# A change to a kernel

A Trainium2 kernel in raw Bass. Each change is traced through the code before it is run; then its result is given, and at the end why.

## The inputs

From the reference program:

~~~python
D_MODEL = 1024
BATCH = 1
SEQ = 256
DEPTH = 2
HEAD_DIM = 64
MOBA_HEADS = 4
DIFF_HEADS = 4
DSA_HEADS = 4
DIFF_V_DIM = 2 * HEAD_DIM
IDX_HEADS = 8
IDX_DIM = 64
MOBA_BLOCK = 256
MOBA_TOPK = 3
DSA_TOPK_MAX = 256
ROPE_THETA = 10000.0
EPS = 1e-6
Q_BLOCK = 128
MOBA_Q_CHUNK = 32
D_FF = -(-8 * D_MODEL // (3 * 256)) * 256
MOBA_W = MOBA_HEADS * HEAD_DIM
DIFF_QK_W = DIFF_HEADS * 2 * HEAD_DIM
DIFF_V_W = DIFF_HEADS * DIFF_V_DIM
DSA_W = DSA_HEADS * HEAD_DIM
IDX_Q_W = IDX_HEADS * IDX_DIM
MIX_W = MOBA_W + DIFF_V_W + DSA_W
IN_COLS = 3 * MOBA_W + 2 * DIFF_QK_W + DIFF_V_W + 3 * DSA_W + IDX_Q_W + IDX_DIM + IDX_HEADS
DEPTH_2 = 1
NEG_INF = -1e30
FORCE_SCORE = 1e4
N_BRANCH = 3
GMLP_WIDTH = 1024
GMLP_GROUPS = 4
GMLP_GROUP_DIM = GMLP_WIDTH // GMLP_GROUPS
GMLP_CHUNK = 128
NSA_HEADS = 16
NSA_KV_GROUPS = 4
NSA_HEAD_DIM = 64
NSA_HPG = NSA_HEADS // NSA_KV_GROUPS
NSA_Q_WIDTH = NSA_HEADS * NSA_HEAD_DIM
NSA_KV_WIDTH = NSA_KV_GROUPS * NSA_HEAD_DIM
CMP_BLOCK = 32
def setup_inputs(seed=0):
    out = dict(first_inputs(seed))
    for name, value in second_inputs(seed + 1).items():
        if name != "x":
            out[name + "_2"] = value
    return out
def setup_inputs(seed=0):
    import zlib
    import numpy as np
    out = dict(_drawn_inputs(seed))
    spreads = {}
    factors = {'gmlp_ln_g_2': 5.362,
     'gmlp_ln_b_2': 5.463,
     'nsa_pe_k_2': 64.0,
     'nsa_pe_v_2': 4.14,
     'rnn_ba_2': 8.0,
     'rnn_bx_2': 3.636,
     'gmlp_bs_2': 3.2,
     'nsa_wk1_2': 3.962,
     'nsa_wk2_2': 3.897}
    for name, (base, spread) in spreads.items():
        noise = np.random.default_rng([zlib.crc32(name.encode()), seed]).standard_normal(out[name].shape)
        drawn = base * np.exp(spread * noise) if base else spread * noise
        out[name] = __import__('jax').numpy.asarray(drawn.astype(out[name].dtype))
    for name, factor in factors.items():
        out[name] = (out[name] * factor).astype(out[name].dtype)
    return out
~~~

## The kernel

This version passes the check below. Parts that the changes do not touch are left out, as marked.

~~~python
from contextlib import ExitStack
import numpy as np
import concourse.bass as bass
from concourse import mybir
F32 = mybir.dt.float32
F32R = mybir.dt.float32r
ALU = mybir.AluOpType
ACT = mybir.ActivationFunctionType
AX = mybir.AxisListType
P = 128
SEQ = 256
RT = SEQ // P
D = 1024
KT = D // P
LAYERS = 2
HD = 64
# ... lines 17 to 20 left out
COLS = 512
UNIT = COLS
SLOT = 4 * UNIT
RING = 3
TOPK = 64
# ... lines 26 to 38 stand in the diff
HALVES = 10
Q2, KC2, VC2, KS2, VS2, KW2, VW2, G2, U2 = 0, 1024, 1280, 1536, 1792, 2048, 2304, 2560, 2608
GATES = 48
V_CUTS = {4: (0, 308), 8: (308, 666), 9: (666, 1024)}
# ... lines 43 to 55 left out
        self.sem, self.n = sem, 0
# ... lines 57 to 59 left out
    def wait(self, eng):
        eng.wait_ge(self.sem, self.n)
def AP_of(base, offset, pattern):
    return bass.AP(base.tensor, base.offset + offset, [list(base.ap[0])] + pattern)
def block_one_and_two(nc, t):
    ctx = ExitStack()
    with ctx:
        def sb(name, shape, dt=F32):
            return ctx.enter_context(nc.sbuf_tensor(name, shape, dt))
        def sem(name):
            return ctx.enter_context(nc.semaphore(name))
# ... lines 71 to 74 left out
        hT = [sb(f"hT_{s}", [P, KT, SEQ], F32R) for s in ("hi", "lo")]
        mixT = [sb(f"mixT_{s}", [P, KT, SEQ], F32R) for s in ("hi", "lo")]
        ffT = [sb(f"ffT_{s}", [P, 2, SEQ], F32R) for s in ("hi", "lo")]
# ... lines 78 to 80 left out
        probs = sb("probs", [P, 3, COLS])
        probsT = sb("probsT", [P, 3, COLS])
        scr = sb("scr", [P, 2, COLS])
        sqr = sb("sqr", [P, COLS])
        gain = sb("gain", [P, D])
        ident = sb("ident", [P, P])
# ... lines 87 to 89 left out
        rope_c = sb("rope_c", [P, RT, HD])
        rope_s = sb("rope_s", [P, RT, HD])
        gain_c = sb("gain_c", [P, RT, 6, HD])
        gain_s = sb("gain_s", [P, RT, 6, HD])
        hgain = headsT[:, T_MK:T_IK, :].rearrange("p a b -> p (a b)")[:, 0:6 * HD].rearrange("p (n d) -> p n d", d=HD)
# ... lines 95 to 103 left out
        par = small[:, 416:416 + 68]
# ... lines 105 to 118 left out
        lam = sb("lam", [P, 4])
        eps = sb("eps", [P, 1])
        ssq = sb("ssq", [P, 16])
        rs_q = sb("rs_q", [P, RT])
        rs_half = sb("rs_half", [P, RT])
        nmax = sb("nmax", [P, 8])
        sums = sb("sums", [P, 2, 8])
        inv = sb("inv", [P, 8])
        hss = sb("hss", [P, RT, 8])
# ... lines 128 to 141 stand in the diff
        gain_loaded = sem("gain_loaded")
        gain_free = sem("gain_free")
        rope_loaded = sem("rope_loaded")
        par_loaded = sem("par_loaded")
        sq_ready = sem("sq_ready")
        rs_ready = sem("rs_ready")
# ... lines 148 to 154 left out
        squares = sem("squares")
# ... lines 156 to 162 stand in the diff
        idx_ready = sem("idx_ready")
# ... lines 164 to 167 left out
        exped = sem("exped")
        pT_ready = sem("pT_ready")
        pT_act = sem("pT_act")
        pT_dve = sem("pT_dve")
        pv_ready = sem("pv_ready")
        o_done = sem("o_done")
        lam_sum = sem("lam_sum")
# ... lines 175 to 180 stand in the diff
        ff_turned = sem("ff_turned")
# ... lines 182 to 254 left out
        def scr_ik(r):
            return scr[:, r, 0:P]
        def free_at(t, i):
            return t * RING + i + 1
        def done_at(t, i):
            return t * RING + i + RING + 1
        def chunk2(b, j):
            return CHUNKS2 + j if b == 30 else ORDER2.index((b, j))
        def width2(b):
            if b not in V_CUTS:
                return COLS
            lo, hi = V_CUTS[b]
# ... lines 267 to 270 left out
        def _(eng):
            def load(t0, i, src):
                n, j = src.shape[1], i % RING
                eng.wait_ge(lo_ready, free_at(t0, i))
                eng.dma_start(raw[j][:, 0:n], src).then_inc(raw_loaded[j], 16)
# ... lines 276 to 293 left out
            def layer_parameters(l):
                for dst, name in ((hgain, "head_gains"), (lamp, "diff_lambda"), (sub_g[:, :], "diff_subln_g"),
                                  (lam_c[:, :], "lam_init")):
                    eng.dma_start(dst, t[name][l].partition_broadcast(P)).then_inc(par_loaded, 16)
            load_first(0, 0, t["w1_groups"][0, 0])
# ... lines 299 to 310 stand in the diff
                    if g == 0:
                        eng.wait_ge(prep, l * 6 + 6)
# ... lines 313 to 350 left out
        def _(eng):
# ... lines 352 to 361 left out
            eng.dma_start(rope_c[:, :, :], t["rope_c"]).then_inc(rope_loaded, 16)
# ... lines 363 to 371 stand in the diff
                    a, b = (gain[:, c:c + n * HD].rearrange("p (n d) -> p n d", d=HD) for c in (0, COLS))
# ... lines 373 to 387 left out
                    if last:
                        ins.then_inc(prep, 1)
# ... lines 390 to 404 stand in the diff
                                           IDX_HEADS ** -0.5, None, ALU.mult))
                pool.wait(eng)
                for r in range(RT):
                    ins = eng.tensor_copy(scr_ik(r).rearrange("p (a d) -> p a d", a=2),
                                          z[:, r, IK:IK + HD].unsqueeze(1).to_broadcast([P, 2, HD]))
                    if r:
# ... lines 411 to 426 stand in the diff
            for r in range(RT):
# ... lines 428 to 435 left out
            eng.wait_ge(par_loaded, 64 * (LAYERS + 1))
            eng.memset(headsT[:, T2_V:T2_V + 4, :], 0.0).then_inc(blank_ready, 1)
            eng.wait_ge(filled, F_SK + 1)
            eng.memset(scr[:, :, :], 0.0).then_inc(blank_ready, 1)
            eng.wait_ge(filled, F_WK + 1)
            eng.memset(probs[:, 0:2, :], 0.0).then_inc(blank_ready, 1)
# ... lines 442 to 448 left out
        def _(eng):
            def three(out, a, a_cols, j, w, start, stop, first=True, n=COLS):
                wh, wl = whi[j][:, w:w + n], wlo[j][:, w:w + n]
                hi, lo = (s[:, a, a_cols] for s in three.act)
# ... lines 453 to 455 left out
            def chunk(t0, i, k0, nk=4, n=COLS, bank_read=None, between=None):
# ... lines 457 to 514 left out
            def turn_heads(l, s, src, pairs):
                eng.wait_ge(prep, l * 6 + s + 1)
                if s > 0:
                    eng.wait_ge(heads_act, l * 6 + s)
                    eng.wait_ge(heads_dve, l * 5 + (1 if s < 3 else s - 1))
                for i in range(0, pairs, 2):
                    for q in range(min(2, pairs - i)):
                        for r in range(RT):
                            mm = eng.transpose(bank[6 + i // 2][:, (q * RT + r) * P:(q * RT + r + 1) * P],
                                               src(i + q, r), ident[:, :])
                    mm.then_inc(heads_turned, 1)
            def index_scores(l, u):
# ... lines 527 to 539 left out
            def attend_scores(A, q, k):
# ... lines 541 to 557 left out
            def attend_turn(A):
                for u in range(3):
                    eng.wait_ge(exped, 3 * A + (1 if u == 0 else 3))
                    for h in range(4):
                        if u == 0:
                            src = probs[:, 0, h * P:(h + 1) * P]
                        else:
                            c = (h // 2) * SEQ + (u - 1) * P
# ... lines 566 to 579 stand in the diff
                mm.then_inc(pv_ready, 1)
            def ffn(t0, i0, l, norm, bank_read, following=None):
                def gate_up(c):
# ... lines 583 to 591 left out
                    eng.wait_ge(lo_ready, done_at(t, i))
# ... lines 593 to 671 left out
            eng.sem_inc(used, RING)
            eng.sem_inc(pv_ready, 1)
# ... lines 674 to 735 stand in the diff
                chunk(t0, 19, 0, bank_read=lambda r: eng.wait_ge(out_added, l * 4 + 1 + r))
                turn_half(l * 3 + 2, 0)
                chunk(t0, 20, 4)
# ... lines 739 to 742 left out
            def product_chunk(b, j, between=None):
                bank_read = lambda r: eng.wait_ge(free[r], product(b) - (b == 8))
                chunk(T2, chunk2(b, j), 4 * j, 4, width2(b), bank_read, between)
            def channel_chunk(b, j):
# ... lines 747 to 750 left out
                eng.wait_ge(lo_ready, done_at(T2, i))
# ... lines 752 to 791 left out
            def group_values(i):
                c0 = (VS2, VW2)[i // 4] + (i % 4) * HD
# ... lines 794 to 957 left out
        def _(eng):
            def split_hi(t0, i, n=SLOT):
                j = i % RING
                eng.wait_ge(raw_loaded[j], 16 * (t0 + i // RING) + 16)
                eng.wait_ge(used, free_at(t0, i))
                eng.activation(whi[j][:, 0:n], raw[j][:, 0:n], ACT.Copy).then_inc(hi_ready, 1)
            def norm_stats():
# ... lines 965 to 969 left out
                eng.activation(ssq[:, 4:6], ssq[:, 2:4], ACT.Exp, scale=-0.5).then_inc(rs_ready, 1)
            def turned_hi_copy(i, dst, scale=1.0, halves=(0, 1), rows=(0, 1)):
                for h in halves:
                    for r in rows:
                        eng.wait_ge(turned, i * 4 + 2 * h + r + 1)
# ... lines 975 to 992 stand in the diff
                    eng.wait_ge(ssq_ready, l * 8 + n + 1)
                    act(eng.activation(ssq[:, 8:16], hss[:, r, :], ACT.Ln, bias=eps[:, 0:1], scale=1.0 / HD))
                    act.wait(eng)
                    eng.activation(hrs[:, r, :], ssq[:, 8:16], ACT.Exp, scale=-0.5).then_inc(hrs_ready, 1)
            def heads_copy(l, s):
                n = (0, 2, 3, 5, 7, 9)[s]
                eng.wait_ge(heads_turned, l * 11 + n + 1)
                t0 = (T_IQ, T_IK, T_DQ, T_DK, T_MQ, T_SQ)[s]
                m = 1 if s == 1 else 2
                eng.activation(headsT[:, t0:t0 + m, :], bank[6][:, 0:m * SEQ].rearrange("p (m c) -> p m c", m=m),
                               ACT.Copy).then_inc(heads_act, 1)
# ... lines 1004 to 1009 left out
            def attend_exp(A, par):
                eng.wait_ge(o_done, A + 1)
                for u in range(3):
# ... lines 1013 to 1015 left out
                    for h in heads:
# ... lines 1017 to 1020 left out
                        if h == heads[-1]:
                            ins.then_inc(exped, 1)
                        else:
                            act(ins)
            def attend_copy(A):
                for u in range(2):
# ... lines 1027 to 1032 stand in the diff
                act.wait(eng)
                eng.activation(dstat[:, 4:8], ssq[:, 6:10], ACT.Exp, scale=-0.5).then_inc(drs, 1)
            def ffn(t0, i0, l, norm, stats, more):
                def step(c, out=bank, first=False, last=False):
# ... lines 1037 to 1042 left out
                    for r in range(RT):
                        if r == 0:
                            eng.wait_ge(rs_ready, norm + 1)
# ... lines 1046 to 1071 left out
            eng.sem_inc(pT_act, 2)
            eng.preload_act_table_set(LN_EXP)
            split_hi(0, 0, 2 * UNIT)
            split_hi(0, 1, 2 * UNIT)
# ... lines 1076 to 1083 stand in the diff
                norm_stats()
# ... lines 1085 to 1127 stand in the diff
                turned_hi_copy(l * 3 + 2, hT, halves=(1,))
                ffn(t0, FFN1, l, 2 * l + 1, norm_stats, True)
                turned_hi_copy(l * 3 + 3, hT, halves=(0,))
            A = LAYERS * NGRP
            def hi2(b, j):
                split_hi(T2, chunk2(b, j), elements2(b))
            def whole(b, r):
                if r == 0:
                    eng.wait_ge(half_ready, half_of(b))
                else:
                    eng.wait_ge(used, done_at(T2, chunk2(b, 1)))
# ... lines 1139 to 1141 left out
            def take_v(b, r, c0=0):
                lo, hi = V_CUTS[b]
# ... lines 1144 to 1353 left out
        def _(eng):
            def split_lo(t0, i, n=SLOT):
                j = i % RING
                eng.wait_ge(hi_ready, t0 * RING + i + 1)
                eng.tensor_tensor(wlo[j][:, 0:n], raw[j][:, 0:n], whi[j][:, 0:n].bitcast(F32),
                                  ALU.subtract).then_inc(lo_ready, 1)
# ... lines 1360 to 1366 left out
            def turned_row_lo(r, h):
                eng.wait_ge(turned_hi, 40 + 2 * r + h + 1)
                cols = slice(r * P, (r + 1) * P)
                eng.tensor_tensor(hT[1][:, 4 * h:4 * h + 4, cols], bank[6 + h][:, :].rearrange("p (k c) -> p k c", k=4),
                                  hT[0][:, 4 * h:4 * h + 4, cols].bitcast(F32), ALU.subtract).then_inc(turned_lo, 1)
            def turned_lo_copy(i, dst, scale=None, halves=(0, 1), rows=(0, 1)):
                for h in halves:
                    for r in rows:
# ... lines 1375 to 1380 left out
                        if scale is None:
                            ins = eng.tensor_tensor(low, src, high, ALU.subtract)
                        else:
# ... lines 1384 to 1408 stand in the diff
                eng.wait_ge(lam_exp, l + 1)
                dve(eng.tensor_tensor(lam[:, 0:1], lam[:, 2:3], lam[:, 3:4], ALU.subtract))
# ... lines 1411 to 1416 stand in the diff
                    eng.wait_ge(squares, l * 8 + 2 * s + r + 1)
                    eng.tensor_reduce(hss[:, r, :], sqr[:, :].rearrange("p (n d) -> p n d", d=HD), AX.X,
                                      ALU.add).then_inc(ssq_ready, 1)
            def heads_copy(l, s):
                n = (0, None, 3, 5, 7, 9)[s]
                eng.wait_ge(heads_turned, l * 11 + n + 2)
                t0 = (T_IQ, None, T_DQ, T_DK, T_MQ, T_SQ)[s] + 2
                eng.tensor_copy(headsT[:, t0:t0 + 2, :], bank[7][:, :].rearrange("p (m c) -> p m c", m=2))\
                   .then_inc(heads_dve, 1)
# ... lines 1426 to 1442 left out
            def topk_rounds(a, b):
                if a == 0:
                    dve(eng.tensor_tensor(index[:, :], index[:, :], causal[:, :], ALU.add))
                    dve.wait(eng)
                for _ in range(a, b):
                    for r, part in enumerate((index[:, 0:P], index[:, P:3 * P])):
                        dve(eng.max(top8[:, r, :], part))
                    dve.wait(eng)
                    for r, part in enumerate((index[:, 0:P], index[:, P:3 * P])):
                        dve(eng.match_replace(part, top8[:, r, :], part, TAKEN))
                    dve.wait(eng)
            def topk_mask():
                dve(eng.tensor_scalar(chosen[:, :], index[:, :], TAKEN / 2, NEG, ALU.is_gt, ALU.mult))
                dve.wait(eng)
                dve(eng.tensor_tensor(chosen[:, :], chosen[:, :], causal[:, :], ALU.add))
                dve.wait(eng)
# ... lines 1459 to 1470 left out
            def attend_copy(A):
                eng.wait_ge(pT_ready, 3 * A + 3)
                eng.wait_ge(pv_ready, A + 1)
                eng.tensor_copy(probsT[:, 2, :], bank[4][:, :]).then_inc(pT_dve, 1)
            def attend_out(A, par, dst):
                eng.wait_ge(pv_ready, A + 2)
                dve(eng.reciprocal(inv[:, :], sums[:, par, :]))
                dve.wait(eng)
                for r in range(RT):
                    ins = eng.tensor_tensor(dst(r), bank[5][:, r * SEQ:(r + 1) * SEQ].rearrange("p (n d) -> p n d", d=HD),
                                            inv[:, 4 * r:4 * r + 4].unsqueeze(2).to_broadcast([P, 4, HD]), ALU.mult)
                    if r:
# ... lines 1483 to 1510 stand in the diff
                   .then_inc(dsq, 1)
            def diff_norm(l, i):
                W = 2 * HD
                a4 = scr[:, 0, :].rearrange("p (n d) -> p n d", d=W)
                dve(eng.tensor_tensor(a4, a4, sub_g[:, :].unsqueeze(1).to_broadcast([P, 4, W]), ALU.mult))
                dve.wait(eng)
                eng.wait_ge(drs, l * 2 + i + 1)
                dve(eng.tensor_tensor(mix[:, :, SEQ + 2 * i * W:SEQ + 2 * (i + 1) * W].rearrange("p r (n d) -> p r n d", d=W),
                                      scr[:, 0, :].rearrange("p (r n d) -> p r n d", r=2, d=W),
                                      dstat[:, 4:8].rearrange("p (r n) -> p r n", r=2).unsqueeze(3).to_broadcast([P, 2, 2, W]),
                                      ALU.mult))
                dve.wait(eng)
# ... lines 1523 to 1591 left out
            eng.sem_inc(lo_ready, RING)
            eng.sem_inc(pT_dve, 1)
            eng.sem_inc(o_done, 2)
# ... lines 1595 to 1600 left out
            eng.sem_inc(gain_free, 1)
            split_lo(0, 0, 2 * UNIT)
            split_lo(0, 1, 2 * UNIT)
            eng.wait_ge(rope_loaded, 32)
# ... lines 1605 to 1669 stand in the diff
                    else:
                        eng.wait_ge(used, done_at(t0, 18 + 2 * i))
                    part = x[:, r, i * COLS:(i + 1) * COLS]
                    eng.tensor_tensor(part, part, bank[r][:, :], ALU.add).then_inc(out_added, 1)
                    eng.wait_ge(out_added, l * 4 + 2 * i + r + 1)
# ... lines 1675 to 1681 stand in the diff
                split_lo(t0, FFN1 + 1)
                turned_lo_copy(l * 3 + 2, hT, halves=(1,))
                eng.wait_ge(rows_ready, 12 * l + 12)
                eng.sem_inc(gain_free, 1)
                ffn(t0, FFN1, l, 2 * l + 1, l * 3 + 3)
                eng.wait_ge(rows_ready, 12 * l + 16)
                eng.sem_inc(gain_free, 1)
# ... lines 1689 to 1691 left out
            def whole(b, r):
                if r == 0:
                    eng.wait_ge(half_ready, half_of(b))
                else:
                    eng.wait_ge(used, done_at(T2, chunk2(b, 1)))
# ... lines 1697 to 2074 left out
def rope_tables():
    inv = 1.0 / (np.float32(10000.0) ** (np.arange(0, HD, 2, dtype=np.float32) / HD))
# ... lines 2077 to 2093 left out
def layout(i):
    t = {}
    t["x"] = i["x"].reshape(SEQ, D)
# ... lines 2097 to 2109 stand in the diff
    for n, name in enumerate(("ff_first", "ff_loop", "ff_last")):
        t[name] = np.stack([f[n] for f in ff])
    again = lambda a: np.concatenate([a, a[-1:]])
# ... lines 2113 to 2127 left out
        return [half(gate, 0), half(w, 0), half(gate, 1), half(w, 1)]
# ... lines 2129 to 2135 stand in the diff
    comp = np.stack([i["nsa_wk1_2"][0].reshape(COMP_K, P, SEQ), i["nsa_wv1_2"][0].reshape(COMP_K, P, SEQ)], 2)
    t["w2_comp"] = comp.reshape(2, 2, 4, P, COLS).transpose(0, 1, 3, 2, 4).reshape(2, 2, P, 4 * COLS)
    wk2 = i["nsa_wk2_2"][0].reshape(2, P, HD).transpose(1, 0, 2)
    wk2 = np.concatenate([wk2, wk2], 2).reshape(P, 256)
# ... lines 2140 to 2163 left out
~~~

## The check

Each version is built for the chip and then run in the instruction-level simulator with its race detector on. The run must end, and the outputs must be finite and agree with the reference within bounds. A version can fail by a data race, a semaphore race, a deadlock, NaN or inf, wrong values, a read of memory that it has not written, or a refusal by the build. The simulator fills memory that was never written with NaN and refuses most reads of bytes that still belong to an earlier tile.

## Change 1, to the kernel above

~~~diff
--- before.py
+++ after.py
@@ -26,13 +26,14 @@
 IDX_HEADS = 8
 FF_STEP = 256
 FF_STEPS = DFF // FF_STEP
-IQ, IK, IW, DQ, DK, DV, MQ, MK, SQ, SK, MV, SV = (
-    0, 512, 576, 584, 1096, 1608, 2120, 2376, 2632, 2888, 3144, 3400)
+IQ, DQ, DK, MQ, MK, SQ, SK, IK, IW, DV, MV, SV = (
+    0, 512, 1024, 1536, 1792, 2048, 2304, 2560, 2624, 2632, 3144, 3400)
+PRODUCTS = ((IQ, 512), (IK, 368), (DQ, 512), (DK, 512), (MQ, 512), (SQ, 512), (IK + 368, 364), (IK + 732, 364))
+HEAD_PRODUCTS = (2, 3, 4, 5)
 HEAD_SETS = (DQ, DK, MQ, SQ)
 Z_COLS = 3656
 LN_EXP = "natural_log_exp_and_others"
 EXP_TANH = "exp_and_others"
-NARROW = 72
 T_IQ, T_SQ, T_SK, T_DQ, T_DK, T_MQ, T_MK, T_IK = 0, 4, 6, 8, 12, 16, 18, 20
 CHUNKS1 = 54
 FFN1 = 21
@@ -128,14 +129,14 @@
         hrs = sb("hrs", [P, RT, 8])
         top8 = sb("top8", [P, 2, 8])
         dstat = sb("dstat", [P, 8])
+        coef = sb("coef", [P, 4])
         bank = [ctx.enter_context(nc.psum_tensor(f"bank{i}", [P, COLS], F32)) for i in range(8)]
         raw_loaded = [sem(f"raw_loaded{j}") for j in range(RING)]
         hi_ready = sem("hi_ready")
         lo_ready = sem("lo_ready")
         used = sem("used")
         half_ready = sem("half_ready")
-        z_act = sem("z_act")
-        z_dve = sem("z_dve")
+        z_rows = [sem(f"z_rows{r}") for r in range(RT)]
         out_added = sem("out_added")
         const_ready = sem("const_ready")
         x_loaded = sem("x_loaded")
@@ -156,7 +157,6 @@
         ssq_ready = sem("ssq_ready")
         hrs_ready = sem("hrs_ready")
         prep = sem("prep")
-        tables_ready = sem("tables_ready")
         heads_turned = sem("heads_turned")
         heads_act = sem("heads_act")
         heads_dve = sem("heads_dve")
@@ -175,6 +175,7 @@
         lam_exp = sem("lam_exp")
         dsq = sem("dsq")
         drs = sem("drs")
+        blended = sem("blended")
         gu_ready = sem("gu_ready")
         silu_ready = sem("silu_ready")
         gu_free = sem("gu_free")
@@ -299,12 +300,10 @@
             layer_parameters(0)
             for l in range(LAYERS):
                 t0 = l * (CHUNKS1 // RING)
-                for g in range(1, 8):
+                for p in range(1, 8):
+                    src = t["w1_groups"][l, p - 1] if 1 < p < 6 else t[f"w1_values{0 if p == 1 else p - 5}"][l]
                     for j in range(2):
-                        if g == 1:
-                            load(t0, 2 * g + 1 + j, t["w1_narrow"][l, j])
-                        else:
-                            load(t0, 2 * g + 1 + j, t["w1_groups"][l, g - (g > 1), j])
+                        load(t0, 2 * p + 1 + j, src[j])
                 for g in range(2):
                     for j in range(2):
                         load(t0, 17 + 2 * g + j, t["w1_out"][l, g, j])
@@ -363,9 +362,20 @@
             eng.dma_start(rope_s[:, :, :], t["rope_s"]).then_inc(rope_loaded, 16)
             eng.wait_ge(rope_loaded, 32)
             for l in range(LAYERS):
-                def projected(i):
-                    eng.wait_ge(z_act, l * 8 + i + 1)
-                    eng.wait_ge(z_dve, l * 8 + i + 1)
+                def projected(p, r):
+                    eng.wait_ge(z_rows[r], l * 8 + p + 1)
+                def tables():
+                    h = HD // 2
+                    eng.wait_ge(par_loaded, 64 * l + 64)
+                    pool(eng.tensor_scalar(hgain[:, 0:3, :], hgain[:, 0:3, :], HD ** -0.5, None, ALU.mult))
+                    pool.wait(eng)
+                    for r in range(RT):
+                        pool(eng.tensor_tensor(gain_c[:, r], hgain[:, :, :],
+                                               rope_c[:, r, :].unsqueeze(1).to_broadcast([P, 6, HD]), ALU.mult))
+                        for a, b in ((0, h), (h, 0)):
+                            pool(eng.tensor_tensor(gain_s[:, r, :, a:a + h], hgain[:, :, b:b + h],
+                                                   rope_s[:, r, a:a + h].unsqueeze(1).to_broadcast([P, 6, h]), ALU.mult))
+                    pool.wait(eng)
                 def rotate(src, ct, st, n, scale=None, last=False):
                     h, m = HD // 2, len(ct)
                     w = n // m
@@ -390,15 +400,16 @@
                     else:
                         pool(ins)
                         pool.wait(eng)
+                tables()
                 eng.wait_ge(gain_free, 2 * l + 1)
-                projected(0)
-                for r in range(RT):
+                for r in range(RT):
+                    projected(0, r)
                     src = z[:, r, IQ:IQ + COLS].rearrange("p (n d) -> p n d", d=HD)
                     rotate(src, [rope_c[:, r, :]], [rope_s[:, r, :]], 8, last=(r == 1))
-                projected(1)
                 eng.wait_ge(prep, l * 6 + 1)
                 eng.wait_ge(lam_sum, l + 1)
                 for r in range(RT):
+                    projected(1, r)
                     src = z[:, r, IK:IK + HD].rearrange("p (n d) -> p n d", d=HD)
                     rotate(src, [rope_c[:, r, :]], [rope_s[:, r, :]], 1)
                     pool(eng.tensor_scalar(z[:, r, IW:IW + IDX_HEADS], z[:, r, IW:IW + IDX_HEADS],
@@ -411,16 +422,14 @@
                         ins.then_inc(prep, 1)
                     else:
                         pool(ins)
-                eng.wait_ge(tables_ready, l + 1)
-                for s, (c0, i, gains) in enumerate(zip(HEAD_SETS, (2, 3, 5, 6), ((1,), (4,), (0, 3), (2, 5)))):
-                    projected(i)
+                for s, (c0, p, gains) in enumerate(zip(HEAD_SETS, HEAD_PRODUCTS, ((1,), (4,), (0, 3), (2, 5)))):
+                    eng.wait_ge(prep, l * 6 + 2 + s)
                     for r in range(RT):
+                        projected(p, r)
                         src = z[:, r, c0:c0 + COLS].rearrange("p (n d) -> p n d", d=HD)
                         rotate(src, [gain_c[:, r, g, :] for g in gains], [gain_s[:, r, g, :] for g in gains], 8,
                                scale=(l * 8 + 2 * s + r + 1, hrs[:, r, :].unsqueeze(2).to_broadcast([P, 8, HD])),
                                last=(r == 1))
-                    if s < 3:
-                        eng.wait_ge(prep, l * 6 + 3 + s)
             eng.wait_ge(gain_free, 4)
             pool(eng.memset(index[:, 0:48], 0.0))
             pool.wait(eng)
@@ -566,14 +575,37 @@
                             src = probs[:, 1 + h % 2, c:c + P]
                         mm = eng.transpose(bank[2 + u][:, h * P:(h + 1) * P], src, ident[:, :])
                     mm.then_inc(pT_ready, 1)
+            def blend_turn(A, d):
+                eng.wait_ge(blended, 2 * d + 1)
+                for n in range(2):
+                    mm = eng.transpose(bank[2][:, n * P:(n + 1) * P], probs[:, 0, n * P:(n + 1) * P], ident[:, :])
+                eng.wait_ge(blended, 2 * d + 2)
+                for kt in range(2):
+                    for n in range(2):
+                        c = n * SEQ + kt * P
+                        out = bank[2][:, (2 + n) * P:(3 + n) * P] if kt == 0 else bank[3][:, n * P:(n + 1) * P]
+                        mm = eng.transpose(out, probs[:, 1, c:c + P], ident[:, :])
+                    mm.then_inc(pT_ready, 2 - kt)
+            def blend_values(A, c0):
+                eng.wait_ge(pT_act, 2 * A + 4)
+                eng.wait_ge(pT_dve, A + 2)
+                eng.wait_ge(o_done, A + 2)
+                for r in range(RT):
+                    for n in range(2):
+                        v = c0 + n * P
+                        for kt in range(r + 1):
+                            b = 2 * (r + kt) + n
+                            mm = eng.matmul(bank[5][:, (2 * r + n) * P:(2 * r + n + 1) * P],
+                                            lhsT=probsT[:, b // 4, b % 4 * P:(b % 4 + 1) * P],
+                                            rhs=z[:, kt, v:v + P], start=(kt == 0), stop=(kt == r))
+                mm.then_inc(pv_ready, 1)
             def attend_values(A, v, dv):
                 eng.wait_ge(pT_act, 2 * A + 4)
                 eng.wait_ge(pT_dve, A + 2)
                 eng.wait_ge(o_done, A + 2)
                 for r in range(RT):
                     for h in range(4):
-                        out = bank[5][:, (4 * r + h) * dv:(4 * r + h + 1) * dv] if dv == HD else \
-                            bank[5 + r][:, h * dv:(h + 1) * dv]
+                        out = bank[5][:, (4 * r + h) * dv:(4 * r + h + 1) * dv]
                         for kt in range(r + 1):
                             mm = eng.matmul(out, lhsT=probsT[:, r + kt, h * P:(h + 1) * P], rhs=v(kt, h),
                                             start=(kt == 0), stop=(kt == r))
@@ -674,62 +706,61 @@
             turn_half(0, 0)
             for l in range(LAYERS):
                 t0, A = l * (CHUNKS1 // RING), l * NGRP
-                def project(i, jj, between=None):
-                    def bank_read(r):
-                        eng.wait_ge((z_act, z_dve)[r], l * 8 + i)
-                    chunk(t0, 2 * i + 1 + jj, 4 * jj, 4, NARROW if i == 1 else COLS, bank_read, between)
+                def project(p, j, between=None):
+                    chunk(t0, 2 * p + 1 + j, 4 * j, 4, PRODUCTS[p][1], lambda r: eng.wait_ge(z_rows[r], l * 8 + p),
+                          between)
                 def zcols(c0):
                     return lambda i, r: z[:, r, c0 + i * P:c0 + (i + 1) * P]
                 def heads_read(s):
                     eng.wait_ge(heads_act, l * 6 + s + 1)
                     eng.wait_ge(heads_dve, l * 5 + s + (s == 0))
+                def values_at(c0):
+                    return lambda kt, h: z[:, kt, c0 + h * HD:c0 + (h + 1) * HD]
                 three.act = hT
                 first_product(t0, l * 3)
                 project(1, 0); project(1, 1)
-                project(2, 0); project(2, 1)
+                project(2, 0)
                 turn_heads(l, 0, zcols(IQ), 4)
+                project(2, 1)
+                turn_heads(l, 1, lambda i, r: scr_ik(r), 1)
                 project(3, 0)
-                turn_heads(l, 1, lambda i, r: scr_ik(r), 1)
+                for u in range(3):
+                    index_scores(l, u)
                 project(3, 1)
-                for u in range(3):
+                for u in range(3, 6):
                     index_scores(l, u)
                 project(4, 0)
                 turn_heads(l, 2, zcols(DQ), 4)
-                for u in range(3, 6):
-                    index_scores(l, u)
+                project(4, 1)
                 turn_heads(l, 3, zcols(DK), 4)
-                project(4, 1)
+                project(5, 0)
                 heads_read(3)
                 eng.wait_ge(idx_relu, l * 6 + 6)
                 attend_scores(A, lambda h: T_DQ + h // 2, lambda h: T_DK + h // 2)
-                project(5, 0); project(5, 1)
-                attend_turn(A)
+                project(5, 1)
                 project(6, 0)
-                attend_scores(A + 1, lambda h: T_DQ + 2 + h // 2, lambda h: T_DK + 2 + h // 2)
-                attend_values(A, lambda kt, h: z[:, kt, DV + (h // 2) * 2 * HD:DV + (h // 2 + 1) * 2 * HD], 2 * HD)
-                project(6, 1)
-                attend_turn(A + 1)
-                eng.wait_ge(o_done, A + 3)
+                blend_turn(A, 2 * l)
                 turn_heads(l, 4, zcols(MQ), 4)
+                project(6, 1, between=lambda: attend_scores(A + 1, lambda h: T_DQ + 2 + h // 2,
+                                                            lambda h: T_DK + 2 + h // 2))
+                blend_values(A, DV)
                 project(7, 0)
+                turn_heads(l, 5, zcols(SQ), 4)
+                blend_turn(A + 1, 2 * l + 1)
                 heads_read(4)
-                attend_scores(A + 2, lambda h: T_MQ + h // 2, lambda h: T_MK + h // 2)
-                attend_values(A + 1, lambda kt, h: z[:, kt, DV + (2 + h // 2) * 2 * HD:DV + (3 + h // 2) * 2 * HD], 2 * HD)
-                project(7, 1)
+                project(7, 1, between=lambda: attend_scores(A + 2, lambda h: T_MQ + h // 2, lambda h: T_MK + h // 2))
+                blend_values(A + 1, DV + 2 * P)
                 attend_turn(A + 2)
-                eng.wait_ge(o_done, A + 4)
-                turn_heads(l, 5, zcols(SQ), 4)
                 heads_read(5)
                 attend_scores(A + 3, lambda h: T_SQ + h // 2, lambda h: T_SK + h // 2)
                 for r in range(RT):
-                    eng.wait_ge((z_act, z_dve)[r], l * 8 + 8)
-                attend_values(A + 2, lambda kt, h: z[:, kt, MV + h * HD:MV + (h + 1) * HD], HD)
+                    eng.wait_ge(z_rows[r], l * 8 + 8)
+                attend_values(A + 2, values_at(MV), HD)
                 turn_half(l * 3 + 1, 0)
                 attend_turn(A + 3)
                 eng.wait_ge(turned_lo, l * 12 + 6)
                 three.act = mixT
-                chunk(t0, 17, 0, between=lambda: attend_values(
-                    A + 3, lambda kt, h: z[:, kt, SV + h * HD:SV + (h + 1) * HD], HD))
+                chunk(t0, 17, 0, between=lambda: attend_values(A + 3, values_at(SV), HD))
                 turn_half(l * 3 + 1, 1)
                 eng.wait_ge(turned_lo, l * 12 + 8)
                 chunk(t0, 18, 4)
@@ -975,18 +1006,22 @@
                         eng.activation(dst[0][:, 4 * h:4 * h + 4, r * P:(r + 1) * P],
                                        bank[6 + r][:, :].rearrange("p (k c) -> p k c", k=4),
                                        ACT.Copy, scale=scale).then_inc(turned_hi, 1)
-            def copy_z0(p, l, i, c0, n=COLS):
-                eng.wait_ge(half_ready, p)
-                eng.activation(z[:, 0, c0:c0 + n], bank[0][:, 0:n], ACT.Copy, scale=ssq[:, 4:5]).then_inc(z_act, 1)
+            def copy_z(l, p, r):
+                c0, n = PRODUCTS[p]
+                if r == 0:
+                    eng.wait_ge(half_ready, l * HALVES + p + 1)
+                else:
+                    eng.wait_ge(used, done_at(l * (CHUNKS1 // RING), 2 * p + 2))
+                eng.activation(z[:, r, c0:c0 + n], bank[r][:, 0:n], ACT.Copy, scale=ssq[:, 4 + r:5 + r])\
+                   .then_inc(z_rows[r], 1)
             def head_stats(l, s):
                 for r in range(RT):
                     n = 2 * s + r
                     c0 = HEAD_SETS[s]
                     if r == 0:
-                        eng.wait_ge(z_dve, l * 8 + (3, 4, 6, 7)[s])
-                        eng.wait_ge(z_act, l * 8 + (3, 4, 6, 7)[s])
                         if s:
                             eng.wait_ge(prep, l * 6 + 2 + s)
+                    eng.wait_ge(z_rows[r], l * 8 + HEAD_PRODUCTS[s] + 1)
                     if s or r:
                         eng.wait_ge(ssq_ready, l * 8 + n)
                     eng.activation(sqr[:, :], z[:, r, c0:c0 + COLS], ACT.Square).then_inc(squares, 1)
@@ -1027,6 +1062,10 @@
                     eng.wait_ge(pT_ready, 3 * A + u + 1)
                     eng.wait_ge(pv_ready, A + 1)
                     eng.activation(probsT[:, u, :], bank[2 + u][:, :], ACT.Copy).then_inc(pT_act, 1)
+            def blend_copy(A):
+                eng.wait_ge(pT_ready, 3 * A + 2)
+                eng.wait_ge(pv_ready, A + 1)
+                eng.activation(probsT[:, 0, :], bank[2][:, :], ACT.Copy).then_inc(pT_act, 2)
             def diff_stats(l, i):
                 eng.wait_ge(dsq, l * 2 + i + 1)
                 act(eng.activation(ssq[:, 6:10], dstat[:, 0:4], ACT.Ln, bias=eps[:, 0:1], scale=1.0 / (2 * HD)))
@@ -1076,8 +1115,7 @@
             turned_hi_copy(0, hT, halves=(0,))
             for l in range(LAYERS):
                 t0, A = l * (CHUNKS1 // RING), l * NGRP
-                hi = lambda i, j: split_hi(t0, 2 * i + 1 + j, 4 * (NARROW if i == 1 else COLS))
-                hr = lambda i: l * HALVES + i + 1
+                hi = lambda p, j: split_hi(t0, 2 * p + 1 + j, 4 * PRODUCTS[p][1])
                 split_hi(t0, 2)
                 if l:
                     eng.wait_ge(down_added, 4 * l)
@@ -1085,43 +1123,44 @@
                 turned_hi_copy(l * 3, hT, halves=(1,))
                 hi(1, 0)
                 eng.wait_ge(rs_ready, 2 * l + 1)
-                copy_z0(hr(0), l, 0, IQ); hi(1, 1)
-                hi(2, 0); copy_z0(hr(1), l, 1, IK, NARROW); hi(2, 1)
+                copy_z(l, 0, 0); hi(1, 1); copy_z(l, 0, 1)
+                hi(2, 0); copy_z(l, 1, 0); copy_z(l, 1, 1); hi(2, 1)
                 eng.wait_ge(lam_sum, l + 1)
                 eng.activation(lam[:, 2:4], lam[:, 0:2], ACT.Exp).then_inc(lam_exp, 1)
-                hi(3, 0); copy_z0(hr(2), l, 2, DQ); hi(3, 1); heads_copy(l, 0)
+                hi(3, 0); heads_copy(l, 0); copy_z(l, 2, 0); copy_z(l, 2, 1); heads_copy(l, 1); hi(3, 1)
                 head_stats(l, 0)
-                hi(4, 0); heads_copy(l, 1); copy_z0(hr(3), l, 3, DK); hi(4, 1)
-                head_stats(l, 1)
+                hi(4, 0)
                 for u in range(3):
                     index_relu(l, u)
-                hi(5, 0); heads_copy(l, 2)
+                copy_z(l, 3, 0); copy_z(l, 3, 1); hi(4, 1)
                 for u in range(3, 6):
                     index_relu(l, u)
-                heads_copy(l, 3); copy_z0(hr(4), l, 4, DV); hi(5, 1)
+                head_stats(l, 1)
+                hi(5, 0); heads_copy(l, 2); copy_z(l, 4, 0); copy_z(l, 4, 1); hi(5, 1); heads_copy(l, 3)
+                hi(6, 0)
                 attend_exp(A, 0)
-                hi(6, 0); copy_z0(hr(5), l, 5, MQ); hi(6, 1)
-                attend_copy(A)
                 head_stats(l, 2)
+                copy_z(l, 5, 0); copy_z(l, 5, 1); hi(6, 1)
+                blend_copy(A)
+                heads_copy(l, 4)
                 hi(7, 0)
+                head_stats(l, 3)
                 attend_exp(A + 1, 1)
+                copy_z(l, 6, 0); copy_z(l, 6, 1); hi(7, 1)
+                heads_copy(l, 5)
+                blend_copy(A + 1)
                 diff_stats(l, 0)
-                copy_z0(hr(6), l, 6, SQ); hi(7, 1)
-                attend_copy(A + 1)
-                heads_copy(l, 4)
-                head_stats(l, 3)
-                hi(8, 0)
+                split_hi(t0, 17)
                 attend_exp(A + 2, 0)
-                copy_z0(hr(7), l, 7, MV)
+                copy_z(l, 7, 0); copy_z(l, 7, 1)
                 attend_copy(A + 2)
-                heads_copy(l, 5)
                 diff_stats(l, 1)
-                hi(8, 1)
+                split_hi(t0, 18)
                 attend_exp(A + 3, 1)
                 turned_hi_copy(l * 3 + 1, mixT, halves=(0,))
                 attend_copy(A + 3)
                 turned_hi_copy(l * 3 + 1, mixT, halves=(1,))
-                hi(9, 0); hi(9, 1)
+                split_hi(t0, 19); split_hi(t0, 20)
                 split_hi(t0, FFN1)
                 turned_hi_copy(l * 3 + 2, hT, halves=(0,))
                 split_hi(t0, FFN1 + 1)
@@ -1384,25 +1423,11 @@
                             ins = eng.scalar_tensor_tensor(out=low, in0=src, scalar=scale, in1=high,
                                                            op0=ALU.mult, op1=ALU.subtract)
                         ins.then_inc(turned_lo, 1)
-            def copy_z1(t0, i, c0, n=COLS):
-                eng.wait_ge(used, done_at(t0, 2 * i + 2))
-                eng.tensor_scalar(z[:, 1, c0:c0 + n], bank[1][:, 0:n], ssq[:, 5:6], None, ALU.mult)\
-                   .then_inc(z_dve, 1)
-            def tables(l):
+            def lambda_sums(l):
                 eng.wait_ge(par_loaded, 64 * l + 64)
-                dve(eng.tensor_scalar(hgain[:, 0:3, :], hgain[:, 0:3, :], HD ** -0.5, None, ALU.mult))
-                dve.wait(eng)
-                h = HD // 2
-                for r in range(RT):
-                    dve(eng.tensor_tensor(gain_c[:, r], hgain[:, :, :],
-                                          rope_c[:, r, :].unsqueeze(1).to_broadcast([P, 6, HD]), ALU.mult))
-                    for a, b in ((0, h), (h, 0)):
-                        dve(eng.tensor_tensor(gain_s[:, r, :, a:a + h], hgain[:, :, b:b + h],
-                                              rope_s[:, r, a:a + h].unsqueeze(1).to_broadcast([P, 6, h]), ALU.mult))
                 dve(eng.tensor_tensor(scr[:, 0, 0:HD], lamp[:, 0, :], lamp[:, 1, :], ALU.mult))
                 dve(eng.tensor_tensor(scr[:, 0, HD:2 * HD], lamp[:, 2, :], lamp[:, 3, :], ALU.mult))
                 dve.wait(eng)
-                eng.sem_inc(tables_ready, 1)
                 eng.tensor_reduce(lam[:, 0:2], scr[:, 0, 0:2 * HD].rearrange("p (a d) -> p a d", a=2), AX.X,
                                   ALU.add).then_inc(lam_sum, 1)
             def lambda_value(l):
@@ -1411,6 +1436,8 @@
                 dve.wait(eng)
                 dve(eng.tensor_tensor(lam[:, 0:1], lam[:, 0:1], lam_c[:, 0:1], ALU.add))
                 dve(eng.tensor_scalar(sub_g[:, :], sub_g[:, :], lam_c[:, 1:2], None, ALU.mult))
+                dve.wait(eng)
+                dve(eng.tensor_scalar(lam[:, 0:1], lam[:, 0:1], -1.0, None, ALU.mult))
                 dve.wait(eng)
             def head_sums(l, s):
                 for r in range(RT):
@@ -1483,28 +1510,43 @@
                         ins.then_inc(o_done, 1)
                     else:
                         dve(ins)
-            def diff_out(A, par):
-                eng.wait_ge(pv_ready, A + 2)
+            def blend(A, par):
+                eng.wait_ge(exped, 3 * A + 3)
                 dve(eng.reciprocal(inv[:, :], sums[:, par, :]))
                 dve.wait(eng)
-                odd = inv[:, :].rearrange("p (n two) -> p n two", two=2)[:, :, 1:2]
-                dve(eng.tensor_scalar(odd, odd, lam[:, 0:1], None, ALU.mult))
+                even, odd = (a[:, :].rearrange("p (n two) -> p n two", two=2)[:, :, i] for i, a in ((0, sums[:, par]), (1, inv)))
+                dve(eng.scalar_tensor_tensor(out=coef[:, :], in0=even, scalar=lam[:, 0:1], in1=odd, op0=ALU.mult,
+                                             op1=ALU.mult))
                 dve.wait(eng)
-                W = 2 * HD
-                for r in range(RT):
-                    o = bank[5 + r][:, :].rearrange("p (n two d) -> p n two d", two=2, d=W)
-                    c = inv[:, 4 * r:4 * r + 4].rearrange("p (n two) -> p n two", two=2)
-                    for w in range(2):
-                        ins = eng.tensor_tensor(scr[:, w, r * 2 * W:(r + 1) * 2 * W].rearrange("p (n d) -> p n d", d=W),
-                                                o[:, :, w, :], c[:, :, w:w + 1].to_broadcast([P, 2, W]), ALU.mult)
-                        if r and w:
-                            ins.then_inc(o_done, 1)
-                            eng.wait_ge(o_done, A + 3)
+                for r in range(RT):
+                    for n in range(2):
+                        if r == 0:
+                            p, q = (probs[:, 0, (2 * n + i) * P:(2 * n + i + 1) * P] for i in range(2))
+                            out = probs[:, 0, n * P:(n + 1) * P]
+                        else:
+                            p, q = (probs[:, 1 + i, n * SEQ:(n + 1) * SEQ] for i in range(2))
+                            out = p
+                        c = 2 * r + n
+                        ins = eng.scalar_tensor_tensor(out=out, in0=q, scalar=coef[:, c:c + 1], in1=p, op0=ALU.mult,
+                                                       op1=ALU.add)
+                        if n:
+                            ins.then_inc(blended, 1)
                         else:
                             dve(ins)
-                dve.wait(eng)
-                dve(eng.tensor_tensor(scr[:, 0, :], scr[:, 0, :], scr[:, 1, :], ALU.subtract))
-                dve.wait(eng)
+                            if r == 0:
+                                dve.wait(eng)
+            def blend_copy(A):
+                eng.wait_ge(pT_ready, 3 * A + 3)
+                eng.wait_ge(pv_ready, A + 1)
+                eng.tensor_copy(probsT[:, 1, 0:2 * P], bank[3][:, 0:2 * P]).then_inc(pT_dve, 1)
+            def diff_out(A):
+                eng.wait_ge(pv_ready, A + 2)
+                W = 2 * HD
+                eng.tensor_tensor(scr[:, 0, :].rearrange("p (n d) -> p n d", d=W),
+                                  bank[5][:, :].rearrange("p (n d) -> p n d", d=W),
+                                  inv[:, :].rearrange("p (n two) -> p n two", two=2)[:, :, 0:1].to_broadcast([P, 4, W]),
+                                  ALU.mult).then_inc(o_done, 1)
+                eng.wait_ge(o_done, A + 3)
                 dve(eng.tensor_tensor(scr[:, 1, :], scr[:, 0, :], scr[:, 0, :], ALU.mult))
                 dve.wait(eng)
                 eng.tensor_reduce(dstat[:, 0:4], scr[:, 1, :].rearrange("p (n d) -> p n d", d=W), AX.X, ALU.add)\
@@ -1605,65 +1647,69 @@
             turned_lo_copy(0, hT, halves=(0,))
             for l in range(LAYERS):
                 t0, A = l * (CHUNKS1 // RING), l * NGRP
-                lo = lambda i, j: split_lo(t0, 2 * i + 1 + j, 4 * (NARROW if i == 1 else COLS))
+                lo = lambda p, j: split_lo(t0, 2 * p + 1 + j, 4 * PRODUCTS[p][1])
                 def take(c0, n, width):
                     return lambda r: mix[:, r, c0:c0 + n * width].rearrange("p (n d) -> p n d", d=width)
                 split_lo(t0, 2)
                 turned_lo_copy(l * 3, hT, halves=(1,))
-                tables(l)
-                lo(1, 0)
-                eng.wait_ge(rs_ready, 2 * l + 1)
-                copy_z1(t0, 0, IQ); lo(1, 1)
-                lo(2, 0); copy_z1(t0, 1, IK, NARROW); lo(2, 1)
+                lambda_sums(l)
+                lo(1, 0); lo(1, 1); lo(2, 0)
                 lambda_value(l)
-                lo(3, 0); copy_z1(t0, 2, DQ); lo(3, 1); heads_copy(l, 0)
+                lo(2, 1); lo(3, 0)
+                heads_copy(l, 0)
                 head_sums(l, 0)
-                lo(4, 0); copy_z1(t0, 3, DK); lo(4, 1)
-                head_sums(l, 1)
+                lo(3, 1)
                 for u in range(3):
                     index_sum(l, u)
-                heads_copy(l, 2); lo(5, 0)
+                lo(4, 0)
+                head_sums(l, 1)
+                lo(4, 1)
                 for u in range(3, 6):
                     index_sum(l, u)
+                heads_copy(l, 2)
+                lo(5, 0)
+                topk_rounds(0, 2)
                 heads_copy(l, 3)
-                topk_rounds(0, 3)
-                copy_z1(t0, 4, DV); lo(5, 1)
+                lo(5, 1)
+                topk_rounds(2, 3)
                 attend_mask(A, causal)
+                lo(6, 0)
+                head_sums(l, 2)
+                blend(A, 0)
+                lo(6, 1)
+                blend_copy(A)
+                heads_copy(l, 4)
                 topk_rounds(3, 4)
-                lo(6, 0); copy_z1(t0, 5, MQ); lo(6, 1)
-                attend_copy(A)
-                head_sums(l, 2)
-                topk_rounds(4, 5)
+                lo(7, 0)
+                head_sums(l, 3)
                 attend_mask(A + 1, causal)
-                lo(7, 0)
-                diff_out(A, 0); diff_norm(l, 0)
-                copy_z1(t0, 6, SQ); lo(7, 1)
-                attend_copy(A + 1)
-                heads_copy(l, 4)
-                head_sums(l, 3)
-                topk_rounds(5, 7)
+                diff_out(A)
+                lo(7, 1)
+                heads_copy(l, 5)
+                blend(A + 1, 1)
+                diff_norm(l, 0)
+                blend_copy(A + 1)
+                topk_rounds(4, 6)
                 attend_mask(A + 2, causal)
-                diff_out(A + 1, 1)
+                split_lo(t0, 17)
+                topk_rounds(6, 8); topk_mask()
+                diff_out(A + 1)
                 attend_copy(A + 2)
-                heads_copy(l, 5)
-                copy_z1(t0, 7, MV)
                 diff_norm(l, 1)
-                topk_rounds(7, 8); topk_mask()
                 attend_mask(A + 3, chosen)
                 attend_out(A + 2, 0, take(0, 4, HD))
                 eng.wait_ge(o_done, A + 5)
                 dve.wait(eng)
                 eng.sem_inc(rows_ready, 2)
-                lo(8, 0)
+                split_lo(t0, 18)
                 turned_lo_copy(l * 3 + 1, mixT, halves=(0,))
                 attend_copy(A + 3)
-                lo(8, 1)
                 attend_out(A + 3, 1, take(768, 4, HD))
                 eng.wait_ge(o_done, A + 6)
                 dve.wait(eng)
                 eng.sem_inc(rows_ready, 2)
                 turned_lo_copy(l * 3 + 1, mixT, halves=(1,))
-                lo(9, 0)
+                split_lo(t0, 19)
                 def add_out(i, r):
                     if r == 0:
                         eng.wait_ge(half_ready, l * HALVES + 8 + i + 1)
@@ -1675,7 +1721,7 @@
                     gain_rows(r, i)
                 eng.wait_ge(gain_loaded, 16 * (2 * l + 1) + 16)
                 add_out(0, 0); add_out(0, 1)
-                lo(9, 1)
+                split_lo(t0, 20)
                 split_lo(t0, FFN1)
                 turned_lo_copy(l * 3 + 2, hT, halves=(0,))
                 add_out(1, 0); add_out(1, 1)
@@ -2097,13 +2143,15 @@
     w = i["w_in"]
     sizes = [256, 256, 256, 512, 512, 512, 256, 256, 256, 512, 64, 8]
     mq, mk, mv, dq, dk, dv, sq, sk, sv, iq, ik, iw = np.split(w, np.cumsum(sizes)[:-1], axis=2)
-    groups = np.concatenate([iq, dq, dk, dv, mq, mk, sq, sk, mv, sv], 2)
+    groups = np.concatenate([iq, dq, dk, mq, mk, sq, sk], 2)
     t["w1_groups"] = np.stack([halves(g) for g in groups])
+    cut = lambda a: a.reshape(2, KT // 2, P, a.shape[1]).transpose(0, 2, 1, 3).reshape(2, P, KT // 2 * a.shape[1])
+    values = np.concatenate([ik, iw, dv, mv, sv], 2)
+    for m, p in enumerate((1, 6, 7)):
+        c0, n = PRODUCTS[p][0] - IK, PRODUCTS[p][1]
+        t[f"w1_values{m}"] = np.stack([cut(v[:, c0:c0 + n]) for v in values])
     kv = np.concatenate([i["w_in_2"][0][:, 3072:3584]], 1)
     t["next_first"] = np.stack([t["w1_groups"][1, 0], halves(kv)[0]])
-    narrow = np.concatenate([ik, iw], 2)
-    t["w1_narrow"] = narrow.reshape(LAYERS, 2, KT // 2, P, NARROW).transpose(0, 1, 3, 2, 4)\
-        .reshape(LAYERS, 2, P, KT // 2 * NARROW)
     t["w1_out"] = np.stack([halves(g) for g in i["w_out"]])
     ff = [ffn_layout(i["w_gate"][l], i["w_up"][l], i["w_down"][l]) for l in range(LAYERS)]
     ff.append(ffn_layout(i["w_ffn_in_2"][0][:, :DFF], i["w_ffn_in_2"][0][:, DFF:], i["w_ffn_out_2"][0]))
@@ -2129,7 +2177,6 @@
     a, b, c = i["w_br_a_2"][0], i["w_br_b_2"][0], i["w_br_c_2"][0]
     cols += branch(ma, a) + [xr, rg] + branch(mb, b) + [mc, c, i["w_o_2"][0]]
     t["w2_groups"] = halves(np.concatenate(cols, 1))
-    cut = lambda a: a.reshape(2, KT // 2, P, a.shape[1]).transpose(0, 2, 1, 3).reshape(2, P, KT // 2 * a.shape[1])
     (_, v0), (_, v1), (_, v2) = (V_CUTS[b] for b in (4, 8, 9))
     t["w2_gates_v"] = cut(np.concatenate([ng, v[:, :v0]], 1))
     t["w2_v"] = np.stack([cut(v[:, v0:v1]), cut(v[:, v1:v2])])
~~~

### Trace

1. Hunks, in order.
 - Column map: z is re-ordered. PRODUCTS gives (start, width) per product, HEAD_PRODUCTS is 2 to 5, and NARROW goes.
 - Allocations: `coef` [P,4] is new. `z_act`/`z_dve` become `z_rows[0..1]`, `tables_ready` goes, `blended` is added.
 - Loads: products 1, 6, 7 come from `w1_values0..2`, 2 to 5 from `w1_groups`.
 - Pool: `tables()` arrives; `projected(p, r)` waits per row; the `prep` wait moves to the top of each set.
 - PE: `blend_turn`, `blend_values`; `attend_values` keeps bank 5 only; new order.
 - ACT: `copy_z` takes both rows, `blend_copy`, new order.
 - DVE: `lambda_sums`, negated lam, `blend`, `blend_copy`, `diff_out` on bank 5 alone, new order.
 - Layout: groups, values, `cut` moved up.

2. Columns and layout. Widths 512+368+4·512+364+364 = 3656 = Z_COLS. Product 1 covers 2560..2928, product 6 covers 2928..3292, product 7 covers 3292..3656. The concatenated ik, iw, dv, mv, sv is 64+8+512+256+256 = 1096 = 368+364+364. Groups are five of 512; `w1_groups[l, p - 1]` for p=2 is dq, for p=5 sq|sk. `cut` gives [2, P, 4n], so a load is 1472 or 1456 columns, under SLOT 2048. `cut` is defined before both uses. This agrees.

3. Do readers of z wait for the right product? `blend_values(A, DV)` reads 2632..2888, all product 1, and `project(2,0)` has waited `z_rows[r] >= 8l+2`. `blend_values(A + 1, DV + 2 * P)` reads 2888..3144, crossing into product 6. `project(7, 0)` precedes it and its bank_read asks `l * 8 + 7` on both rows. MV and SV follow the explicit `l * 8 + 8`. Pool waits `8l+p+1` for the row it rotates; `head_stats` the same. Ordered.

4. Tables on Pool. It has waited `rope_loaded` 32, and `par_loaded, 64 * l + 64` covers four DMAs of 16. The in-place hgain scale is followed by `pool.wait`, as are the products. hgain lies in headsT[18:20], which DVE `heads_copy(l,4)` overwrites; that waits for turn 4, which waits `prep` 6l+5, after the tables. All operands are SBUF, legal for Pool. The scr copies still wait `lam_sum`.

5. Algebra of the blend. coef = sum_even · (−lam) · inv_odd. Then p + coef·q, times inv_even in `diff_out`, gives p/s_e − lam·q/s_o. Row 0 takes blocks 2n and 2n+1; row 1 takes probs[1] and probs[2] at n·SEQ, which matches `c = (h // 2) * SEQ + (u - 1) * P`. Sum index 4r+h makes pair 2r+n; bank 5 columns are (2r+n)·P. lam is negated after a `dve.wait`.

6. In-place hazards. For r=0, n=0 reads block 1 and n=1 writes it; `if r == 0: dve.wait(eng)` lies between. For r=1 the outputs are exact overlays of p. `inv` must survive until `diff_out`: blend(A), diff_out(A), blend(A+1), diff_out(A+1), attend_out(A+2) is DVE's order, so it does. sums[:,0] is rewritten by exp A+2 only after o_done A+3, which is diff_out(A).

7. Counts. `blend_turn` adds 2 for kt=0 and 1 for kt=1, so pT_ready still rises 3 per A. ACT adds 2 to pT_act and DVE 1 to pT_dve, matching `2 * A + 4` and `A + 2` with the starting 2 and 1. blended: d=0 waits 1, 2; d=3 waits 7, 8; blend adds 2 each. o_done rises one per A. probsT block 2(r+kt)+n gives 0,1 / 2,3 / 4,5, the last pair in probsT[:,1,0:256], written by DVE. All are written before PE reads.

8. Banks. `blend_turn` writes banks 2 and 3 after blend, which waited `exped` 3A+3, so the scores have been read. PE writes bank 3 while ACT copies bank 2: separate banks. Dropping bank 6 from the values is why the o_done waits before `turn_heads` could go. `blend_values` closes each start/stop group before the next opens in bank 5, as the Trainium skill's PSUM page requires of groups that share a bank and quadrant and each begin with a start.

9. Does attend_scores(A+1) overwrite bank 3 while DVE's `blend_copy` reads it? Formerly ACT read banks 2 and 3 and DVE bank 4; now DVE reads bank 3. PE after `blend_turn(A)` waits for turn 4's heads and lo 14, both independent of DVE's copy. The waits of attend_scores are left out. A joint wait on both counters closes it; a per-bank wait would leave bank 3 open. Undecided by the printed lines, so it stays a risk.

10. Ring and engine order, chunk i needing chunk i−3 used. ACT: hi 3, z0 row 0, hi 4, z0 row 1, hi 5, z1, hi 6, lam exp. DVE: lo 3, 4, 5, lambda_value. hi 6 needs chunk 3, whose lo is done; no cycle. Next hi 7, heads 0, z2, heads 1, hi 8 against lo 6, 7, heads 0, sums 0, lo 8: turn 0 needs prep 6l+1 and chunk 5 only.

11. Middle: ACT relu 0-2, z3, hi 10, relu 3-5, head_stats 1; DVE index_sum 0-2, lo 9, head_sums 1, lo 10, index_sum 3-5. head_sums 1 needs head_stats 1, behind relu 5. With three relu buffers, relu 5 needs only index_sum 2. With two it would need index_sum 3, a cycle. The relu lines are left out; the grouping by three matches three units, which proves nothing but points to no cycle.

12. Later: chunk 12, 13 → blend(A) needs exp A and head_stats 2, which precede ACT's `blend_copy`; then turn 4, chunk 14 with scores A+1, exp A+1, z6, chunk 15, turn 5, blend_turn(A+1). DVE's `diff_norm(l,0)` waits drs behind ACT's blend_copy(A+1), which needs blend(A+1), already issued ahead of diff_norm. Tail: hi 17 needs chunk 14, hi 18 chunk 15, hi 20 chunk 17; attend_values A+2 needs diff_out(A+1), before the DVE copy. It advances.

13. Probs reuse: DVE's attend_mask for A+1, ahead of exp A+1, reads scores that PE issues after blend_turn(A); the skill's TensorE page states matmuls complete in program order, so the transposes have read probs.

14. Forecast: no certain fault appears. The riskiest access is the new DVE read of bank 3, followed by the relu/head_sums order; both rest on hidden waits. What is printed is consistent in values, counts and waits, so a pass is likelier than not, with a bank 3 race the leading alternative.

Verdict before the run: it passes the check (chance of passing: 68 in 100).

### Result

The version passed the check.

## Why change 1 passed

A near version deadlocked:

~~~text
DeadlockException: Deadlock detected!
simulate(): machine quiescent with 18 timeline(s) still parked — deadlock:
  core 0 I-107: parked on SemWait { wait: SyncWait { sync_type: semaphore, id: 104, ant_name: Some("lo_ready"), wait_mode: sem_ge_imm, wait_value: Some(23), wait_reg: None }, receive_overhead_ns: 0 }
  core 0 I-1467: parked on SemWait { wait: SyncWait { sync_type: semaphore, id: 118, ant_name: Some("rows_ready"), wait_mode: sem_ge_imm, wait_value: Some(7), wait_reg: None }, receive_overhead_ns: 12 }
[cut]
~~~

From that version to this one:

~~~diff
--- before.py
+++ after.py
@@ -1705,5 +1705,4 @@
                 turned_lo_copy(l * 3 + 1, mixT, halves=(0,))
                 attend_copy(A + 3)
-                split_lo(t0, 19)
                 attend_out(A + 3, 1, take(768, 4, HD))
                 eng.wait_ge(o_done, A + 6)
@@ -1711,4 +1710,5 @@
                 eng.sem_inc(rows_ready, 2)
                 turned_lo_copy(l * 3 + 1, mixT, halves=(1,))
+                split_lo(t0, 19)
                 def add_out(i, r):
                     if r == 0:
~~~

The most fragile spot is where `split_lo(t0, 19)` stands on DVE. `split_lo` waits `hi_ready, t0 * RING + i + 1`, which is 20 in layer 0. ACT issues `split_hi(t0, 19)` only after `turned_hi_copy(l * 3 + 1, mixT, halves=(1,))`. That copy waits for PE's turn of mix half 1, whose rows DVE announces with the second `eng.sem_inc(rows_ready, 2)`, after `attend_out(A + 3, 1, take(768, 4, HD))`.

The near version put the split ahead of that `attend_out`. DVE then waited for ACT, ACT for PE, and PE for DVE's rows.

The message fits. `rows_ready` 7 is the count for row 0 of half 1 (likely PE's `turn_half`, whose wait is left out; 4 + 2 + 0 + 1 by the pattern of `turned`). `lo_ready` 23 is 3 seeded plus splits 0 to 19, so it needs split 19. The waiter is likely the load of chunk 22, since `free_at` gives 22 + 1.

This version splits chunk 19 after the second `sem_inc` and the half 1 low copy, so the ring opens. `split_lo(t0, 18)` may stand earlier because ACT issues `split_hi(t0, 18)` before `attend_exp(A + 3, 1)`. The rule comes from the code's queue order; the message confirms it.

The trace in hindsight. The forecast was right, but the spot that the near version breaks was not traced. Step 12 comes closest: its tail covers "hi 17 needs chunk 14, hi 18 chunk 15, hi 20 chunk 17", skips 19, and does not follow `rows_ready` through PE and ACT back to DVE. Steps 2 to 8 close the values, counts and in-place hazards.



Steps 9 and 11 rested on left-out waits. The pass shows no bank 3 race flagged in the run and no relu cycle there; it does not show which line orders bank 3, nor settle the chip.

To carry over. When chunk splits are moved among attention steps on in-order queues, check for each moved split what its partner on the other engine stands behind, and whether that needs something the moving engine issues later.
